# A change to a kernel

A Trainium2 kernel in raw Bass. Each change is traced through the code before it is run; then its result is given, and at the end why.

## The inputs

From the reference program:

~~~python
D_MODEL = 1024
BATCH = 1
SEQ = 1024
DEPTH = 2
DEC_BATCH = 8
DEC_SEQ = 1
PAST_LEN = 8192
PAGE_SIZE = 128
N_EVEN = (DEPTH + 1) // 2
N_ODD = DEPTH // 2
CHUNK = 64
EPS = 1e-6
NEG = -1e30
A_HEADS = 4
A_DK = 128
A_DV = 128
CONV_W = 4
A_QK = A_HEADS * A_DK
A_V = A_HEADS * A_DV
A_CONV_CH = 2 * A_QK + A_V
B_HEADS = 4
B_DK = 128
B_DV = 128
B_QK = B_HEADS * B_DK
B_V = B_HEADS * B_DV
ROPE_BASE = 10000.0
IN_A = A_CONV_CH + 2 * A_HEADS + A_V + 2 * B_QK + 2 * B_V
MIX_A = A_V + B_V
C_HEADS = 4
C_DK = 128
C_DV = 256
C_QK = C_HEADS * C_DK
C_V = C_HEADS * C_DV
IN_C = 2 * C_QK + 2 * C_V + 2 * C_HEADS
D_FF = 4 * D_MODEL
kernel_name = 'hybrid_gdn_retention_mlstm_step'
~~~

The reference program's inputs, by name, type and shape:

~~~text
x_prompt: float32 [1, 1024, 1024]
x_sample: float32 [8, 1, 1024]
state_conv_a: float32 [1, 8, 3, 1536]
state_delta_a: float32 [1, 8, 4, 128, 128]
state_ret_b: float32 [1, 8, 4, 128, 128]
state_mlstm_C: float32 [1, 8, 4, 128, 256]
state_mlstm_n: float32 [1, 8, 4, 128]
state_mlstm_m: float32 [1, 8, 4]
norm_mix_a: float32 [1, 1024]
w_in_a: float32 [1, 1024, 4104]
w_conv_a: float32 [1, 4, 1536]
a_log: float32 [1, 4]
dt_bias: float32 [1, 4]
gdn_gain: float32 [1, 128]
ret_gain: float32 [1, 128]
w_out_a: float32 [1, 1024, 1024]
norm_mix_c: float32 [1, 1024]
w_in_c: float32 [1, 1024, 3080]
b_gate_c: float32 [1, 8]
mlstm_gain: float32 [1, 256]
w_out_c: float32 [1, 1024, 1024]
norm_ffn: float32 [2, 1024]
w_up: float32 [2, 1024, 4096]
w_down: float32 [2, 4096, 1024]
final_gain: float32 [1024]
~~~

## The kernel

This version passes the check below. Parts that the changes do not touch are left out, as marked.

~~~python
from contextlib import ExitStack, contextmanager
import numpy as np
import concourse.bass as bass
from concourse import mybir
ALU = mybir.AluOpType
ACT = mybir.ActivationFunctionType
F32 = mybir.dt.float32
F32R = mybir.dt.float32r
P = 128
D_MODEL = 1024
SEQ = 1024
NB = 8
TOK = SEQ + NB
NT = 3
TT = TOK // NT
KC = D_MODEL // P
HEADS = 4
DK = 128
C = 128
# ... lines 20 to 23 left out
GROUPS = D_FF // D_MODEL
EPS = 1e-6
PAST_LEN = 8192
ROPE_BASE = 10000.0
# ... lines 28 to 45 stand in the diff
V_CONV = 48
V_M0 = V_CONV + 48
V_N0 = V_M0 + NB
V_HIST = V_N0 + HEADS * NB
V_ALL = V_HIST + 12 * 3 * NB
# ... lines 51 to 54 left out
class Tally:
    def __init__(self, eng, step):
        self.eng, self.step = eng, step
        self.n, self.names, self.last = {}, {}, None
        self.i, self.per = None, {}
# ... lines 60 to 64 left out
    def made(self, sem):
        key = sem.name
        self.n[key] = self.n.get(key, 0) + 1
        self.last = (sem, key)
        self.at = self._value(key)
        return sem, 1
    def stepped(self):
        return self.made(self.step)
    def settle(self):
        self.eng.wait_ge(self.last[0], self.at)
    def awaited(self, sem, by=1):
        key = "w " + sem.name
        self.n[key] = self.n.get(key, 0) + by
        return sem, self._value(key)
# ... lines 79 to 91 left out
def build(nc, io):
    with ExitStack() as ctx:
        def sem(name):
            return ctx.enter_context(nc.semaphore(name))
        base = (nc.sbuf_base + 31) // 32 * 32
        cursor = [base]
        def place(name, shape, dtype=F32, at=None):
            size = int(np.prod(shape[1:])) * 4
            if at is None:
                at = cursor[0]
                cursor[0] += (size + 31) // 32 * 32
            return nc.alloc_sbuf_tensor_at(name, list(shape), dtype, offset=at)
        R = TOK * 4
        raw = [place(f"w_raw{s}", [P, KC, P]) for s in range(2)]
        w_hi = [place(f"w_hi{s}", [P, KC, P], F32R) for s in range(2)]
        w_lo = [place(f"w_lo{s}", [P, KC, P], F32R) for s in range(2)]
        region = []
        ops = []
# ... lines 110 to 113 left out
        H = place("h", [P, KC, TOK])
        MIX = place("mix", [P, KC, TOK], at=h_at)
        extra = cursor[0]
        SSQ = place("ssq", [P, TOK])
        SQT = place("sq_third", [P, TOK])
        consts = place("consts", [P, K_ALL])
        vec = place("vec", [P, V_ALL])
# ... lines 121 to 123 left out
        convo = place("conv_out_rows", [P, 12, 3 + 3 * NB])
# ... lines 125 to 135 left out
        T_third = place("mlp_t", [P, TT], at=extra)
        U_third = place("mlp_u", [P, TT], at=extra + TT * 4)
        slots = []
        for layer in range(2):
# ... lines 140 to 145 stand in the diff
        rows_c = place("gate_rows_c", [P, TOK], at=h_at + 7 * R)
        ident, ones, causal = (consts[:, k:k + P] for k in (K_ID, K_ONE, K_CAUS))
        PJ = ctx.enter_context(nc.psum_tensor("proj", [P, NT, 512], F32))
        MB = [ctx.enter_context(nc.psum_tensor(f"bank{b}", [P, 512], F32)) for b in range(5)]
        w_loaded = [sem("w_loaded0"), sem("w_loaded1")]
# ... lines 151 to 156 stand in the diff
        state_in, state_final, stored = sem("state_in"), sem("state_final"), sem("stored")
        dve_step, act_step = sem("dve_step"), sem("act_step")
        setup_done = sem("setup_done")
        to_act, to_dve, to_pe = sem("to_act"), sem("to_dve"), sem("to_pe")
        act_to_pe = sem("act_to_pe")
        y_done = sem("y_done")
        full = {r: [sem(f"full_{r}{b}") for b in range(5)] for r in ("dve", "act")}
        drained = {r: [sem(f"drained_{r}{b}") for b in range(5)] for r in ("dve", "act")}
        def third(a, tt):
            return a[:, tt * TT:(tt + 1) * TT]
# ... lines 167 to 174 left out
        XR = {"mix0": 24, "xg1": 48, "hid0": 72, "xg2": 168, "mix1": 192, "xg3": 216, "hid1": 240}
        block = ctx.enter_context(nc.Block())
        @block.sync
        def _(sp):
# ... lines 179 to 185 left out
        def _(pool):
            def split(s, loads, done, free):
# ... lines 188 to 192 left out
                nc.gpsimd.tensor_tensor(w_lo[s][:], raw[s][:], w_hi[s][:].bitcast(F32),
                                        ALU.subtract).then_inc(w_split, 1)
# ... lines 195 to 201 left out
        def _(pe):
            n = Tally(pe, None)
            owner = [None] * 5
            def claim(b, reader):
                if owner[b]:
                    pe.wait_ge(drained[owner[b]][b], n.n["f" + owner[b] + str(b)])
                owner[b] = reader
            def publish(ins, b):
# ... lines 210 to 233 stand in the diff
                pe.wait_ge(ssq_added, 21 * (number + 1))
                for tt in range(NT):
                    claim(tt, "act")
                    publish(nc.tensor.matmul(MB[tt][:, 0:TT], ones, third(SSQ, tt), start=True, stop=True), tt)
            def over_partitions(lhs, src, reader):
# ... lines 239 to 241 left out
            def per_chunk(b, reader, half, f):
                claim(b, reader)
                for q in range(4):
                    last = f(MB[b][:, q * C:(q + 1) * C], 4 * half + q)
# ... lines 246 to 252 left out
            def sample_outer(values):
# ... lines 254 to 256 left out
                for j, v in enumerate(values):
                    last = nc.tensor.transpose(MB[4][0:NB, (j + 1) * P:(j + 2) * P], v, ident)
                publish(last, 4)
            def mixer_ab(s, h, delta):
# ... lines 261 to 341 left out
            def mixer_c(s, h):
# ... lines 343 to 363 left out
                for c in range(NC_):
# ... lines 365 to 374 left out
                    last = mm(MB[2][:, c:c + 1], chunk(QKW, c), ones[:, 0:1], False, True)
# ... lines 376 to 378 left out
                    for j, v in enumerate((chunk(V0, c), chunk(V1, c), ones[:, 0:1])):
                        last = mm(MB[3][:, j * P:j * P + v.shape[1]], chunk(Kd, c), v)
# ... lines 381 to 397 left out
                for j in range(2):
                    yield "outer"
                    pe.wait_ge(*n.awaited(to_pe))
                    for half in range(2):
                        claim(half, "dve")
                        publish(mm(MB[half][:], krow[0:NB, :], s[11][0:NB, half * 512:(half + 1) * 512]), half)
                yield "output"
                pe.wait_ge(*n.awaited(act_to_pe))
                for tt in range(NT):
# ... lines 407 to 416 stand in the diff
                for k in range(KC):
                    tile(t0 + 16 * g + k, (t0 + k) % 2, X)
                for k in range(KC):
                    tile(t0 + 16 * g + 8 + k, (t0 + k) % 2, Y, hid + 24 * g if k == 0 else None)
            def rows_turned(rows, count):
                pe.wait_ge(*n.awaited(to_pe))
                for half in range(2):
                    claim(half, "dve")
                    for q in range(4):
                        last = nc.tensor.transpose(MB[half][:, q * count:(q + 1) * count],
# ... lines 427 to 429 left out
            def projections(t0, count, X):
                for t in range(t0, t0 + count):
                    yield from tile_steps(t, t % 2, X)
            def weave(mixer, following, fill):
                for place in mixer:
                    for _ in range(fill[place]):
                        next(following, None)
                for _ in following:
                    pass
            XA, XB = ops
            pe.wait_ge(setup_done, 1)
            pe.wait_ge(consts_in, 32)
            tile(0, 0, XA, 0, first=True)
            norm_finish(0)
            for _ in projections(T_AB, 4, XA):
                pass
# ... lines 446 to 469 stand in the diff
            n = Tally(v, dve_step)
            tt_, ts_, stt = nc.vector.tensor_tensor, nc.vector.tensor_scalar, nc.vector.scalar_tensor_tensor
            def take(b):
                v.wait_ge(*n.awaited(full["dve"][b]))
                return MB[b]
            def done(b):
                return n.made(drained["dve"][b])
            def step(ins):
                ins.then_inc(*n.stepped())
                n.settle()
            def tell(sem):
                n.settle()
                v.sem_inc(*n.made(sem))
            def drain(t, tt, f):
                v.wait_ge(proj_full, 3 * t + tt + 1)
# ... lines 485 to 500 stand in the diff
            def project_steps(t, dst, scale=None):
                def f(ps, tt):
                    if scale is None:
                        return tt_(third(dst, tt), ps, third(rbc, tt), ALU.mult)
                    return stt(third(dst, tt), ps, scale, third(rbc, tt), ALU.mult, ALU.mult)
                for tt in range(NT):
                    drain(t, tt, f)
                    yield
            def projections(s, t0, u, count):
# ... lines 510 to 535 stand in the diff
                        step(nc.vector.tensor_copy(hi, m))
                        tt_(lo, m, hi.bitcast(F32), ALU.subtract).then_inc(x_ready, 1)
            def sample_outer(vm, j, pairs):
                step(tt_(cut(vm[0:NB, 0:NB * P], NB), rep(vrow[0:NB, j * P:(j + 1) * P], NB),
                         spread(consts[0:NB, K_ID:K_ID + NB], P), ALU.mult))
            def mixer_ab(s, h, delta, unit):
                def gate():
                    v.wait_ge(*n.awaited(to_dve))
                    step(stt(MIX[:, unit, :], s[16][:], 1.0, s[3][:], ALU.add, ALU.mult))
                def conv(x):
                    blk = x * HEADS + h
                    src, dst = s[x], s[4 + x]
# ... lines 548 to 561 left out
                if delta:
# ... lines 563 to 568 left out
                    for c in range(NC_):
                        last = ts_(chunk(s[11], c), chunk(s[7], c), gcol[:, c, h:h + 1], 0.0, ALU.subtract, ALU.min)
# ... lines 571 to 729 left out
            def mixer_c(s, h):
# ... lines 731 to 829 left out
                for half in range(2):
                    ps = take(2 + half)
                    for x in (12, 14):
                        o = chunk(s[x], 4 * half, 4)
                        last = tt_(o, o, ps[:], ALU.mult)
# ... lines 835 to 843 left out
            def mlp(t0, X, Y, number, gain, Xn):
                def up(t, c):
                    for tt in range(NT):
                        drain(t, tt, lambda ps, tt: tt_(T_third[:], ps, third(rbc, tt), ALU.mult))
                        v.wait_ge(proj_drained, 3 * t + tt + 1)
                        step(stt(U_third[:], T_third[:], 0.0, T_third[:], ALU.max, ALU.mult))
                        hi, lo = (y[:, c, tt * TT:(tt + 1) * TT] for y in Y)
                        step(nc.vector.tensor_copy(hi, U_third[:]))
                        tt_(lo, U_third[:], hi.bitcast(F32), ALU.subtract).then_inc(x_ready, 1)
                v.wait_ge(*n.awaited(rbc_ready))
                with n.loop(GROUPS - 1, {dve_step.name: 2 * NT * KC}) as g:
                    for c in range(KC):
                        up(t0 + 16 * g + c, c)
                    for c in range(KC):
                        for tt in range(NT):
                            hh = H[:, c, tt * TT:(tt + 1) * TT]
                            drain(t0 + 16 * g + 8 + c, tt, lambda ps, tt: tt_(hh, hh, ps, ALU.add))
                t1 = t0 + 16 * (GROUPS - 1)
                for c in range(KC):
# ... lines 863 to 869 stand in the diff
            v.wait_ge(consts_in, 32)
            for a, m in ((V_CONV, 48), (V_GDN, 4)):
                last = ts_(vec[:, a:a + m], vec[:, a:a + m], 0.5, None, ALU.mult)
            last.then_inc(setup_done, 1)
# ... lines 874 to 880 stand in the diff
            for tt in range(NT):
                v.wait_ge(proj_full, tt + 1)
                step(tt_(s[12][0:HEADS, tt * TT:(tt + 1) * TT], PJ[0:HEADS, tt, 0:TT], rbc[0:HEADS, tt * TT:(tt + 1) * TT], ALU.mult))
                tt_(rows_a[32:36, tt * TT:(tt + 1) * TT], PJ[32:36, tt, 0:TT],
                    rbc[32:36, tt * TT:(tt + 1) * TT], ALU.mult).then_inc(proj_drained, 1)
            v.wait_ge(proj_drained, NT)
            first = projections(s, T_AB, 0, 4)
            a = s[12][0:HEADS, :]
            ts_(a, a, vec[0:HEADS, V_DTB:V_DTB + 1], None, ALU.add).then_inc(*n.made(to_act))
# ... lines 890 to 898 left out
            ts_(rows_a[32:36, :], rows_a[32:36, :], 0.5, 0.5, ALU.mult, ALU.add).then_inc(*n.made(to_pe))
            for _ in first:
                pass
            for half in range(2):
                ps = take(half)
                nc.vector.tensor_copy(gcol[:, 4 * half:4 * half + 4, :], cut(ps[:, 0:4 * 36], 4)).then_inc(*done(half))
            n.settle()
            tell(to_act)
            v.wait_ge(*n.awaited(to_dve))
            step(stt(negbe[:], negbe[:], -1.0, gcol[:, :, 32:36], ALU.mult, ALU.mult))
            v.wait_ge(mask_in, 32)
# ... lines 910 to 920 stand in the diff
            v.wait_ge(h_spilled, 16 * KC)
            step(nc.vector.memset(rows_c[0:100, :], 0.0))
            I, F, B, Mr = (s[j][0:HEADS, :] for j in (12, 13, 14, 15))
            for tt in range(NT):
                v.wait_ge(proj_full, 3 * T_GC + tt + 1)
                step(tt_(I[:, tt * TT:(tt + 1) * TT], PJ[0:HEADS, tt, 0:TT], rbc[0:HEADS, tt * TT:(tt + 1) * TT], ALU.mult))
                tt_(F[:, tt * TT:(tt + 1) * TT], PJ[32:36, tt, 0:TT], rbc[32:36, tt * TT:(tt + 1) * TT],
                    ALU.mult).then_inc(proj_drained, 1)
            all_drained(T_GC)
            first = projections(s, T_C, 0, 6)
            step(ts_(I, I, vec[0:HEADS, V_BI:V_BI + 1], None, ALU.add))
            ts_(F, F, vec[0:HEADS, V_BF:V_BF + 1], None, ALU.add).then_inc(*n.made(to_act))
# ... lines 933 to 951 left out
            tt_(rows_c[96:100, :], I, B, ALU.subtract).then_inc(*n.made(to_pe))
# ... lines 953 to 956 left out
            for half in range(2):
                ps = take(half)
                nc.vector.tensor_copy(gcol[:, 4 * half:4 * half + 4, HEADS:2 * HEADS], cut(ps[:, 0:400], 4)[:, :, 64:68])
                nc.vector.tensor_copy(gcol[:, 4 * half:4 * half + 4, 0:HEADS],
                                      cut(ps[:, 0:400], 4)[:, :, 96:100]).then_inc(*done(half))
            tell(to_act)
            v.wait_ge(*n.awaited(to_dve))
            v.wait_ge(stored, n.awaited(stored, 48)[1])
# ... lines 965 to 975 stand in the diff
                stt(H[:, c, :], H[:, c, :], vcol(V_GAIN["final"] + c), rbc[:], ALU.mult, ALU.mult).then_inc(y_done, 1)
        @block.scalar
        def _(a):
# ... lines 979 to 981 left out
            def take(b):
                a.wait_ge(*n.awaited(full["act"][b]))
                return MB[b]
            def done(b):
                return n.made(drained["act"][b])
            def step(ins):
                ins.then_inc(*n.stepped())
                n.settle()
            def tell(sem):
                n.settle()
                a.sem_inc(*n.made(sem))
            def rsqrt_of_banks(dst, scale, sig):
                for tt in range(NT):
                    ps = take(tt)
# ... lines 996 to 1018 stand in the diff
                        ps = take(tt)
                        act(third(s[8], tt), ps[:, 0:TT], ACT.Copy).then_inc(*done(tt))
                act(s[16][:], s[3][:], ACT.Tanh, scale=0.5).then_inc(*n.made(to_dve))
                if delta:
                    a.wait_ge(*n.awaited(to_act))
                    act(s[10][:], s[4][:], ACT.Tanh).then_inc(*n.made(to_dve))
                    a.wait_ge(*n.awaited(to_act))
                    act(s[7][:], s[7][:], ACT.Exp)
                    act(s[11][:, 0:SEQ], s[11][:, 0:SEQ], ACT.Exp).then_inc(*n.made(to_dve))
                    a.wait_ge(*n.awaited(to_act))
                    act(s[10][:], s[4][:], ACT.Square).then_inc(*n.made(act_to_pe))
                    a.wait_ge(*n.awaited(to_act))
                    act(s[12][:], s[5][:], ACT.Tanh).then_inc(*n.made(to_dve))
                    a.wait_ge(*n.awaited(to_act))
                    act(s[12][:], s[5][:], ACT.Square).then_inc(*n.made(act_to_pe))
                    a.wait_ge(*n.awaited(to_act))
                    act(s[13][:], s[6][:], ACT.Tanh).then_inc(*n.made(to_dve))
                    nc.scalar.preload_act_table_set(LNEXP)
                    for sq in (10, 12):
                        rsqrt_of_banks(s[sq], 1.0, to_dve)
                    OT = s[6]
                else:
                    for x in range(2):
                        rot = s[(12, 14)[x]]
                        act(rot[0:64, :], s[x][64:128, :], ACT.Copy)
                        act(rot[64:128, :], s[x][0:64, :], ACT.Copy).then_inc(*n.made(to_dve))
                    OT = s[11]
                for c in range(NC_):
# ... lines 1047 to 1060 stand in the diff
                last.then_inc(*n.made(to_dve))
                a.wait_ge(*n.awaited(to_act))
                act(s[11][:, 0:SEQ], s[11][:, 0:SEQ], ACT.Exp)
                for j in (8, 10):
                    act(small[:, j * NB:(j + 1) * NB], small[:, j * NB:(j + 1) * NB], ACT.Exp)
                for tt in range(NT):
                    ps = take(tt)
                    act(third(s[6], tt), ps[:, 0:TT], ACT.Exp).then_inc(*done(tt))
                n.settle()
                tell(to_dve)
                for c in range(NC_):
                    for j, x in enumerate((12, 14)):
# ... lines 1073 to 1078 stand in the diff
                store(io["p_n"][h], S[:, 2 * P:2 * P + 1])
                store(io["s_n"][h], vec[:, V_N0 + h * NB:V_N0 + (h + 1) * NB])
                a.wait_ge(*n.awaited(to_act))
                act(s[10][:], s[12][:], ACT.Square)
                act(s[11][:], s[14][:], ACT.Square).then_inc(*n.made(act_to_pe))
                nc.scalar.preload_act_table_set(LNEXP)
                rsqrt_of_banks(s[10], 1.0 / (2 * P), to_dve)
            a.dma_start(consts[:], io["consts"]).then_inc(consts_in, 16)
            a.dma_start(vec[:], io["vec"]).then_inc(consts_in, 16)
            for c in range(KC):
# ... lines 1089 to 1098 stand in the diff
            a.wait_ge(mask_in, 16)
            a.dma_start(levels[:], io["levels"].rearrange("p (l m) -> p l m", l=LEVELS)).then_inc(mask_in, 16)
            s = slots[0]
            a.wait_ge(*n.awaited(to_act))
# ... lines 1103 to 1107 left out
            act(rows_a[32:36, :], rows_a[32:36, :], ACT.Tanh, scale=0.5).then_inc(*n.made(to_dve))
            a.wait_ge(*n.awaited(to_act))
            act(negbe[:], gcol[:, :, 0:HEADS], ACT.Exp).then_inc(*n.made(to_dve))
            for u in range(2 * HEADS):
                if u == HEADS:
                    a.wait_ge(proj_drained, 3 * (T_AB + 4 * u))
# ... lines 1114 to 1127 stand in the diff
            s = slots[1]
            a.dma_start(s[11][0:HEADS, :], io["scan_mask"]).then_inc(mask_in, 16)
            a.wait_ge(*n.awaited(to_act))
# ... lines 1131 to 1133 left out
            act(t, t, ACT.Ln, bias=eps[0:HEADS, 1:2]).then_inc(*n.made(to_dve))
            a.wait_ge(*n.awaited(to_act))
            store(io["p_m"], s[15][0:HEADS, SEQ - 1:SEQ])
            store(io["s_m"], s[15][0:HEADS, SEQ:TOK])
# ... lines 1138 to 1146 stand in the diff
                a.dma_start(io["y"][c], H[:, c, :]).then_inc(stored, 16)
            total = 16 * (2 * 2 * HEADS + 1 + 2 + 4 * HEADS + KC)
            a.wait_ge(stored, total)
            a.wait_ge(h_spilled, 16 * KC)
def shape_constants():
    f = np.float32
    i = np.arange(P)
    consts = np.zeros((P, K_ALL), f)
    consts[:, K_ID:K_ID + P] = np.eye(P)
# ... lines 1156 to 1182 left out
def kernel(x_prompt, x_sample, state_conv_a, state_delta_a, state_ret_b, state_mlstm_C, state_mlstm_n, state_mlstm_m,
# ... lines 1184 to 1187 left out
    def arr(a):
        return np.asarray(a)
    f = np.float32
    def tiles_of(w, rows, cols):
        w = arr(w)[rows:rows + D_MODEL]
        return [w[:, c:c + P].reshape(KC, P, P).transpose(1, 0, 2) for c in cols]
# ... lines 1194 to 1198 left out
    def mlp_tiles(layer):
        out = []
        for g in range(GROUPS):
# ... lines 1202 to 1219 stand in the diff
    for name, a in (("mix_a", arr(norm_mix_a)[0]), ("ffn0", arr(norm_ffn)[0]), ("mix_c", arr(norm_mix_c)[0]),
                    ("ffn1", arr(norm_ffn)[1]), ("final", arr(final_gain))):
        vec[:, V_GAIN[name]:V_GAIN[name] + KC] = a.reshape(KC, P).T
    vec[:, V_GDN] = arr(gdn_gain)[0]
# ... lines 1224 to 1245 left out
    io = {k: nc.dram_tensor(k, a.shape, F32, kind="ExternalInput").ap() for k, a in ins.items()}
    io.update({k: nc.dram_tensor(k, s, F32, kind="ExternalOutput").ap() for k, s in outs.items()})
    io["h_spill"] = nc.dram_tensor("h_spill", (KC, P, TOK), F32, kind="Internal").ap()
# ... lines 1249 to 1260 left out
    return tuple(np.ascontiguousarray(o) for o in out)
~~~

## The check

Each version is built for the chip and then run in the instruction-level simulator with its race detector on. The run must end, and the outputs must be finite and agree with the reference within bounds. A version can fail by a data race, a semaphore race, a deadlock, NaN or inf, wrong values, a read of memory that it has not written, or a refusal by the build. The simulator fills memory that was never written with NaN and refuses most reads of bytes that still belong to an earlier tile. The race detector takes semaphore waits and drains, with what follows from them, as order. Queue order serves between TensorE's matmuls and transposes, except in the row-tile case below; on another engine it does not order a compute instruction's write after an earlier compute instruction's read, whatever the distance. It also counts as data races, when nothing orders them, two engines on one PSUM bank and 32-partition quadrant, reads included; two matmuls from different row tiles of one tiling mode into one bank and quadrant; and two Pool instructions in which different Q7 cores both read or both write the same 16 partitions, the cores being counted from each operand's start partition. A wait on an engine's compute instruction covers its earlier compute instructions. Most reads of SBUF or PSUM bytes last written under another tensor's name are refused, padding included.

## Change 1, to the kernel above

~~~diff
--- before.py
+++ after.py
@@ -28,18 +28,24 @@
 QSCALE = DK ** -0.5
 T_AB = 1
 T_OUTA = T_AB + 2 * HEADS * 4
-T_MLP0 = T_OUTA + KC
+T_MLP0 = T_OUTA + KC + 1
 T_GC = T_MLP0 + GROUPS * 2 * KC
 T_C = T_GC + 1
 T_OUTC = T_C + HEADS * 6
-T_MLP1 = T_OUTC + KC
+T_MLP1 = T_OUTC + KC + 1
 TILES = T_MLP1 + GROUPS * 2 * KC
+KTAIL = (1, 2)
+PARTIAL = ((3, 0, 1, 2), (4, 5, 2, 3))
+ORDER = ((3, 4, 0, 5, 1, 6, 2, 7), (4, 0, 5, 6, 2, 1, 3, 7))
+IN_TURN = tuple(range(KC))
 DELTA_FILL = {"conv q": 20, "conv k": 16, "conv v": 14, "norm": 2, "operands": 8, "level": 0, "scan": 1,
               "state": 1, "residual": 1, "values": 0, "sample": 2, "rows": 2, "outer": 4, "output": 6}
 RETENTION_FILL = {"gate": 5, "rope q": 10, "rope k": 10, "operands": 8, "scan": 8,
                   "state": 4, "sample": 4, "rows": 5, "outer": 6, "output": 8}
 MLSTM_FILL = {"gate 0": 12, "gate 1": 8, "operands": 8, "scan": 10,
               "state": 6, "den": 4, "sample": 8, "rows": 8, "outer": 10, "output": 14}
+MLSTM_LAST_FILL = {"gate 0": 4, "gate 1": 4, "operands": 6, "scan": 6,
+                   "state": 3, "den": 3, "sample": 3, "rows": 4, "outer": 6, "output": 13}
 V_GAIN = {"mix_a": 0, "ffn0": 8, "mix_c": 16, "ffn1": 24, "final": 32}
 V_GDN, V_RET, V_ML = 40, 41, 42
 V_DTB, V_ALOG, V_BI, V_BF = 44, 45, 46, 47
@@ -140,6 +146,10 @@
             r0 = region[1 - layer]
             slots.append([place(f"s{layer}_{i}", [P, TOK], at=r0 + i * R) for i in range(16)]
                          + [place(f"s{layer}_{16 + i}", [P, TOK], at=extra + i * R) for i in range(2)])
+        tail_w = [(place("tail_hi0", [P, 4, P], F32R, at=region[1] + 15 * R),
+                   place("tail_lo0", [P, 4, P], F32R, at=region[1] + 15 * R + 4 * P * 4)),
+                  (place("tail_hi1", [P, 8, P], F32R, at=region[0] + 7 * R),
+                   place("tail_lo1", [P, 8, P], F32R, at=region[0] + 15 * R))]
         ss_c = place("sample_C", [P, NB, 2 * P], at=region[0] + 8 * R)
         levels = place("levels", [P, LEVELS, P], at=h_at + 6 * R)
         rows_a = place("gate_rows_a", [P, TOK], at=h_at + 7 * R)
@@ -151,6 +161,7 @@
         w_hi_done, w_split = sem("w_hi_done"), sem("w_split")
         proj_full, proj_drained = sem("proj_full"), sem("proj_drained")
         x_ready = sem("x_ready")
+        mix_hi, h_added = sem("mix_hi"), sem("h_added")
         sq_made, ssq_added, rbc_ready = sem("sq_made"), sem("ssq_added"), sem("rbc_ready")
         consts_in, h_in = sem("consts_in"), [sem(f"h_in{i}") for i in range(KC)]
         h_spilled, mask_in, bconst_in = sem("h_spilled"), sem("mask_in"), sem("bconst_in")
@@ -210,24 +221,24 @@
                 key = "f" + owner[b] + str(b)
                 n.n[key] = n.n.get(key, 0) + 1
                 ins.then_inc(full[owner[b]][b], 1)
-            def tile(t, slot, X, ready=None, first=False):
-                for _ in tile_steps(t, slot, X, ready, first):
+            def tile(t, slot, X, ready=None, first=False, order=IN_TURN):
+                for _ in tile_steps(t, slot, X, ready, first, order):
                     pass
-            def tile_steps(t, slot, X, ready=None, first=False):
+            def tile_steps(t, slot, X, ready=None, first=False, order=IN_TURN):
                 hi, lo = X
                 pe.wait_ge(w_split, t + 1)
                 for tt in range(NT):
                     if not first:
                         pe.wait_ge(proj_drained, 3 * t + tt - 2)
-                    for k in range(KC):
+                    for at, k in enumerate(order):
                         if ready is not None:
-                            pe.wait_ge(x_ready, ready + 3 * k + tt + 1)
+                            pe.wait_ge(x_ready, ready + 3 * at + tt + 1)
                         for j, (w, x) in enumerate(((w_hi, hi), (w_hi, lo), (w_lo, hi))):
                             last = nc.tensor.matmul(PJ[:, tt, 0:TT], w[slot][:, k, :],
                                                     x[:, k, tt * TT:(tt + 1) * TT],
-                                                    start=(k == 0 and j == 0),
-                                                    stop=(k == KC - 1 and j == 2))
-                        if k == KC - 1:
+                                                    start=(at == 0 and j == 0),
+                                                    stop=(at == len(order) - 1 and j == 2))
+                        if at == len(order) - 1:
                             last.then_inc(proj_full, 1)
                         yield
             def norm_finish(number):
@@ -407,10 +418,36 @@
                     claim(tt, "act")
                     mm(MB[tt][:, 0:TT], ones, third(s[10], tt), True, False)
                     publish(mm(MB[tt][:, 0:TT], ones, third(s[11], tt), False, True), tt)
-            def mlp(t0, X, Y, ready, hid):
+            def out_partial(layer, t0, X, ready):
+                pe.wait_ge(proj_drained, 3 * t0 + 3)
+                pe.sem_inc(proj_full, 3)
+                for j in range(4):
+                    t = t0 + 1 + j
+                    yield from tile_steps(t, t % 2, X, ready if j == 0 else None,
+                                          order=IN_TURN[:KC - KTAIL[layer]])
+            def out_rest(layer, t0, X, ready):
+                hi, lo = X
+                thi, tlo = tail_w[layer]
+                t, kt = t0 + 5, KTAIL[layer]
+                pe.wait_ge(x_ready, ready + 3 * KC)
+                for chunk_ in ORDER[layer]:
+                    if chunk_ not in PARTIAL[layer]:
+                        tile(t, t % 2, X)
+                        t += 1
+                        continue
+                    n0 = PARTIAL[layer].index(chunk_)
+                    for tt in range(NT):
+                        claim(tt, "dve")
+                        for k in range(kt):
+                            for j, (w, x) in enumerate(((thi, hi), (thi, lo), (tlo, hi))):
+                                last = nc.tensor.matmul(MB[tt][:, 0:TT], w[:, k * 4 + n0, :],
+                                                        x[:, KC - kt + k, tt * TT:(tt + 1) * TT],
+                                                        start=(k == 0 and j == 0), stop=(k == kt - 1 and j == 2))
+                        publish(last, tt)
+            def mlp(t0, X, Y, ready, hid, order):
                 with n.loop(GROUPS - 1, {}) as g:
                     for k in range(KC):
-                        tile(t0 + 16 * g + k, (t0 + k) % 2, X, ready if k == 0 else None)
+                        tile(t0 + 16 * g + k, (t0 + k) % 2, X, ready if k == 0 else None, order=order)
                     for k in range(KC):
                         tile(t0 + 16 * g + 8 + k, (t0 + k) % 2, Y, hid + 24 * g if k == 0 else None)
                 g = GROUPS - 1
@@ -446,24 +483,24 @@
             rows_turned(rows_a, 36)
             for u in range(2 * HEADS):
                 mixer = mixer_ab(slots[0], u % HEADS, u < HEADS)
-                following = projections(T_AB + 4 * u + 4, 4 if u < 2 * HEADS - 1 else 0, XA)
+                following = (projections(T_AB + 4 * u + 4, 4, XA) if u < 2 * HEADS - 1
+                             else out_partial(0, T_OUTA, XA, XR["mix0"]))
                 weave(mixer, following, DELTA_FILL if u < HEADS else RETENTION_FILL)
-            for k in range(KC):
-                tile(T_OUTA + k, (T_OUTA + k) % 2, XA, XR["mix0"] if k == 0 else None)
+            out_rest(0, T_OUTA, XA, XR["mix0"])
             norm_finish(1)
-            mlp(T_MLP0, XB, XA, XR["xg1"], XR["hid0"])
+            mlp(T_MLP0, XB, XA, XR["xg1"], XR["hid0"], ORDER[0])
             tile(T_GC, T_GC % 2, XB, XR["xg2"])
             norm_finish(2)
             for _ in projections(T_C, 6, XB):
                 pass
             rows_turned(rows_c, 100)
             for u in range(HEADS):
-                following = projections(T_C + 6 * u + 6, 6 if u < HEADS - 1 else 0, XB)
-                weave(mixer_c(slots[1], u), following, MLSTM_FILL)
-            for k in range(KC):
-                tile(T_OUTC + k, (T_OUTC + k) % 2, XB, XR["mix1"] if k == 0 else None)
+                following = (projections(T_C + 6 * u + 6, 6, XB) if u < HEADS - 1
+                             else out_partial(1, T_OUTC, XB, XR["mix1"]))
+                weave(mixer_c(slots[1], u), following, MLSTM_FILL if u < HEADS - 1 else MLSTM_LAST_FILL)
+            out_rest(1, T_OUTC, XB, XR["mix1"])
             norm_finish(3)
-            mlp(T_MLP1, XA, XB, XR["xg3"], XR["hid1"])
+            mlp(T_MLP1, XA, XB, XR["xg3"], XR["hid1"], ORDER[1])
             norm_finish(4)
         @block.vector
         def _(v):
@@ -485,16 +522,20 @@
                 f(PJ[:, tt, 0:TT], tt).then_inc(proj_drained, 1)
             def vcol(k):
                 return vec[:, k:k + 1]
-            def norm_chunk(c, tt, number, gain, X):
+            def norm_chunk(c, at, tt, number, gain, X, hi_by_act=False):
                 hh = H[:, c, tt * TT:(tt + 1) * TT]
+                if hi_by_act:
+                    v.wait_ge(*n.awaited(sq_made))
                 if X is not None:
                     hi, lo = (x[:, c, tt * TT:(tt + 1) * TT] for x in X)
-                    step(ts_(hi, hh, vcol(gain + c), None, ALU.mult))
+                    if not hi_by_act:
+                        step(ts_(hi, hh, vcol(gain + c), None, ALU.mult))
                     stt(lo, hh, vcol(gain + c), hi.bitcast(F32), ALU.mult, ALU.subtract).then_inc(x_ready, 1)
-                v.wait_ge(*n.awaited(sq_made))
-                if c:
+                if not hi_by_act:
+                    v.wait_ge(*n.awaited(sq_made))
+                if at:
                     tt_(third(SSQ, tt), third(SSQ, tt), third(SQT, tt), ALU.add).then_inc(ssq_added, 1)
-                    v.wait_ge(ssq_added, 21 * number + 3 * (c - 1) + tt + 1)
+                    v.wait_ge(ssq_added, 21 * number + 3 * (at - 1) + tt + 1)
             def project(t, dst, scale=None):
                 for _ in project_steps(t, dst, scale):
                     pass
@@ -510,26 +551,59 @@
                 order = (3, 0, 1, 2) if count == 4 else (4, 5, 2, 3, 0, 1)
                 for j in range(count):
                     yield from project_steps(t0 + count * u + j, s[order[j]], QSCALE if (count, order[j]) == (6, 1) else None)
-            def weave(mixer, following, fill):
+            def weave(mixer, following, fill, per=KC):
                 steps = 0
                 for place in mixer:
-                    for _ in range((steps + fill[place]) // KC - steps // KC):
+                    for _ in range((steps + fill[place]) // per - steps // per):
                         next(following, None)
                     steps += fill[place]
                 for _ in following:
                     pass
             def all_drained(t):
                 v.wait_ge(proj_drained, 3 * t + 3)
-            def residual(t0, c, number, gain, X, reload=False, wait=True):
-                if reload:
-                    v.wait_ge(h_in[c], 16 * reload)
+            def residual(t, c, at, number, gain, X):
                 for tt in range(NT):
                     hh = H[:, c, tt * TT:(tt + 1) * TT]
-                    drain(t0 + c, tt, lambda ps, tt: tt_(hh, hh, ps, ALU.add))
-                    v.wait_ge(proj_drained, 3 * (t0 + c) + tt + 1)
-                    norm_chunk(c, tt, number, gain, X)
-            def mix_split(X, t_last):
-                for c in range(KC):
+                    drain(t, tt, lambda ps, tt: tt_(hh, hh, ps, ALU.add))
+                    v.wait_ge(proj_drained, 3 * t + tt + 1)
+                    norm_chunk(c, at, tt, number, gain, X)
+            def out_start(layer, t0, X):
+                for c in range(KC - KTAIL[layer]):
+                    v.wait_ge(*n.awaited(mix_hi))
+                    for tt in range(NT):
+                        hi, lo = (x[:, c, tt * TT:(tt + 1) * TT] for x in X)
+                        tt_(lo, MIX[:, c, tt * TT:(tt + 1) * TT], hi.bitcast(F32), ALU.subtract).then_inc(x_ready, 1)
+                    if c == 0:
+                        v.wait_ge(w_split, t0 + 1)
+                        m = 4 * KTAIL[layer]
+                        for dst, src in zip(tail_w[layer], (w_hi, w_lo)):
+                            last = nc.vector.tensor_copy(dst[:], src[t0 % 2][:, 0:m, :].bitcast(F32))
+                        step(last)
+                        v.sem_inc(proj_drained, 3)
+            def out_partial(s, layer, t0):
+                for j in range(4):
+                    dst = s[PARTIAL[layer][j]]
+                    for tt in range(NT):
+                        drain(t0 + 1 + j, tt, lambda ps, tt: nc.vector.tensor_copy(third(dst, tt), ps))
+                        yield
+            def out_rest(s, layer, t0, number, gain, X, loads):
+                t = t0 + 5
+                for at, c in enumerate(ORDER[layer]):
+                    v.wait_ge(h_in[c], 16 * loads)
+                    if c not in PARTIAL[layer]:
+                        residual(t, c, at, number, gain, X)
+                        t += 1
+                        continue
+                    for tt in range(NT):
+                        ps = take(tt)
+                        hh, part = H[:, c, tt * TT:(tt + 1) * TT], third(s[c], tt)
+                        tt_(part, part, ps[:, 0:TT], ALU.add).then_inc(*done(tt))
+                        n.settle()
+                        tt_(hh, hh, part, ALU.add).then_inc(*n.made(h_added))
+                        n.settle()
+                        norm_chunk(c, at, tt, number, gain, X)
+            def mix_split(X, layer):
+                for c in range(KC - KTAIL[layer], KC):
                     for tt in range(NT):
                         hi, lo = (x[:, c, tt * TT:(tt + 1) * TT] for x in X)
                         m = MIX[:, c, tt * TT:(tt + 1) * TT]
@@ -863,7 +937,7 @@
                     up(t1 + c, c)
                 v.wait_ge(x_ready, XR["hid0" if number == 2 else "hid1"] + 24 * GROUPS)
                 for c in range(KC):
-                    residual(t1 + 8, c, number, gain, Xn)
+                    residual(t1 + 8 + c, c, c, number, gain, Xn)
             XA, XB = ops
             nc.vector.memset(eps[:, 0:1], EPS)
             nc.vector.memset(eps[:, 1:2], 1.0)
@@ -874,7 +948,7 @@
             for c in range(KC):
                 v.wait_ge(h_in[c], 16)
                 for tt in range(NT):
-                    norm_chunk(c, tt, 0, V_GAIN["mix_a"], XA)
+                    norm_chunk(c, c, tt, 0, V_GAIN["mix_a"], XA, hi_by_act=True)
             s = slots[0]
             step(nc.vector.memset(rows_a[0:36, :], 0.0))
             v.wait_ge(*n.awaited(rbc_ready))
@@ -910,11 +984,14 @@
             for u in range(2 * HEADS):
                 all_drained(T_AB + 4 * u + 3)
                 tell(to_act)
-                following = projections(s, T_AB, u + 1, 4) if u < 2 * HEADS - 1 else iter(())
-                weave(mixer_ab(s, u % HEADS, u < HEADS, u), following, DELTA_FILL if u < HEADS else RETENTION_FILL)
-            mix_split(XA, T_OUTA - 1)
-            for c in range(KC):
-                residual(T_OUTA, c, 1, V_GAIN["ffn0"], XB, reload=2)
+                mixer = mixer_ab(s, u % HEADS, u < HEADS, u)
+                if u < 2 * HEADS - 1:
+                    weave(mixer, projections(s, T_AB, u + 1, 4), DELTA_FILL if u < HEADS else RETENTION_FILL)
+                else:
+                    out_start(0, T_OUTA, XA)
+                    weave(mixer, out_partial(s, 0, T_OUTA), RETENTION_FILL, KC - KTAIL[0])
+            mix_split(XA, 0)
+            out_rest(s, 0, T_OUTA, 1, V_GAIN["ffn0"], XB, 2)
             mlp(T_MLP0, XB, XA, 2, V_GAIN["mix_c"], XB)
             s = slots[1]
             v.wait_ge(*n.awaited(rbc_ready))
@@ -965,11 +1042,13 @@
             for u in range(HEADS):
                 all_drained(T_C + 6 * u + 5)
                 tell(to_act)
-                following = projections(s, T_C, u + 1, 6) if u < HEADS - 1 else iter(())
-                weave(mixer_c(s, u), following, MLSTM_FILL)
-            mix_split(XB, T_OUTC - 1)
-            for c in range(KC):
-                residual(T_OUTC, c, 3, V_GAIN["ffn1"], XA, reload=3)
+                if u < HEADS - 1:
+                    weave(mixer_c(s, u), projections(s, T_C, u + 1, 6), MLSTM_FILL)
+                else:
+                    out_start(1, T_OUTC, XB)
+                    weave(mixer_c(s, u), out_partial(s, 1, T_OUTC), MLSTM_LAST_FILL, KC - KTAIL[1])
+            mix_split(XB, 1)
+            out_rest(s, 1, T_OUTC, 3, V_GAIN["ffn1"], XA, 3)
             mlp(T_MLP1, XA, XB, 4, V_GAIN["final"], None)
             v.wait_ge(*n.awaited(rbc_ready))
             for c in range(KC):
@@ -996,23 +1075,38 @@
                     act(third(dst, tt), ps[:, 0:TT], ACT.Ln, bias=eps[:, 0:1], scale=scale).then_inc(*done(tt))
                 n.settle()
                 act(dst[:], dst[:], ACT.Exp, scale=-0.5).then_inc(*n.made(sig))
-            def squares(c, tt, number):
+            def squares(c, at, tt, number):
                 hh = H[:, c, tt * TT:(tt + 1) * TT]
-                if c >= 2:
-                    a.wait_ge(ssq_added, 21 * number + 3 * (c - 2) + tt + 1)
-                act(third(SQT if c else SSQ, tt), hh, ACT.Square).then_inc(sq_made, 1)
-            def norm_of(t0, number, after=None):
-                for c in range(KC):
+                if at >= 2:
+                    a.wait_ge(ssq_added, 21 * number + 3 * (at - 2) + tt + 1)
+                act(third(SQT if at else SSQ, tt), hh, ACT.Square).then_inc(sq_made, 1)
+            def norm_of(t0, number, after=None, layer=None):
+                t = t0
+                for at, c in enumerate(IN_TURN if layer is None else ORDER[layer]):
+                    partial = layer is not None and c in PARTIAL[layer]
                     for tt in range(NT):
-                        a.wait_ge(proj_drained, 3 * (t0 + c) + tt + 1)
-                        squares(c, tt, number)
+                        if partial:
+                            a.wait_ge(*n.awaited(h_added))
+                        else:
+                            a.wait_ge(proj_drained, 3 * t + tt + 1)
+                        squares(c, at, tt, number)
+                    t += not partial
                     if after:
                         after(c)
                 rsqrt_of_banks(rbc, 1.0 / D_MODEL, rbc_ready)
             def store(dst, src):
                 a.dma_start(dst, src).then_inc(stored, 16)
-            def mixer_ab(s, h, delta):
+            def mix_high(layer, X):
+                for c in range(KC - KTAIL[layer]):
+                    act(X[0][:, c, :], MIX[:, c, :], ACT.Copy).then_inc(mix_hi, 1)
+            def reload(src, base, chunks):
+                for c in chunks:
+                    a.wait_ge(x_ready, base + 3 * c + 3)
+                    a.dma_start(H[:, c, :], src[c]).then_inc(h_in[c], 16)
+            def mixer_ab(s, h, delta, start=None, midway=None):
                 a.wait_ge(*n.awaited(to_act))
+                if start:
+                    start()
                 a.dma_start(s[9][:, 0:NB * P], io["state_a" if delta else "state_b"][h]).then_inc(state_in, 16)
                 if delta:
                     for tt in range(NT):
@@ -1047,14 +1141,18 @@
                     ps = take(2)
                     act(chunk(OT, c), ps[:, 0:C], ACT.Copy).then_inc(*done(2))
                 n.settle()
+                if midway:
+                    midway()
                 a.wait_ge(*n.awaited(to_act))
                 store(io["s_state_a" if delta else "s_state_b"][h], s[9][:, 0:NB * P])
                 store(io["p_state_a" if delta else "p_state_b"][h], S[:, 0:P])
                 act(s[12][:], OT[:], ACT.Square).then_inc(*n.made(act_to_pe))
                 nc.scalar.preload_act_table_set(LNEXP)
                 rsqrt_of_banks(s[12], 1.0 / DK, to_dve)
-            def mixer_c(s, h):
+            def mixer_c(s, h, start=None, midway=None):
                 a.wait_ge(*n.awaited(to_act))
+                if start:
+                    start()
                 a.dma_start(ss_c[:], io["state_c"][h].rearrange("p (b v) -> p b v", b=NB)).then_inc(state_in, 16)
                 for j in range(2):
                     last = act(s[16 + j][:], s[4 + j][:], ACT.Tanh, scale=0.5)
@@ -1073,6 +1171,8 @@
                         ps = take(j)
                         act(chunk(s[x], c), ps[:, 0:C], ACT.Copy).then_inc(*done(j))
                 tell(to_dve)
+                if midway:
+                    midway()
                 a.wait_ge(*n.awaited(to_act))
                 store(io["s_state_c"][h].rearrange("p (b v) -> p b v", b=NB), ss_c[:])
                 store(io["p_state_c"][h], S[:, 0:2 * P])
@@ -1089,10 +1189,13 @@
                 a.dma_start(H[:, c, :], io["x"][c]).then_inc(h_in[c], 16)
             a.dma_start(slots[0][11][0:HEADS, :], io["scan_mask"]).then_inc(mask_in, 16)
             a.wait_ge(setup_done, 1)
+            XH = ops[0][0]
             for c in range(KC):
                 a.wait_ge(h_in[c], 16)
                 for tt in range(NT):
-                    squares(c, tt, 0)
+                    act(XH[:, c, tt * TT:(tt + 1) * TT], H[:, c, tt * TT:(tt + 1) * TT], ACT.Copy,
+                        scale=vec[:, V_GAIN["mix_a"] + c:V_GAIN["mix_a"] + c + 1])
+                    squares(c, c, tt, 0)
             nc.scalar.preload_act_table_set(LNEXP)
             rsqrt_of_banks(rbc, 1.0 / D_MODEL, rbc_ready)
             a.wait_ge(x_ready, 24)
@@ -1114,14 +1217,14 @@
                     a.dma_start(s[4][:], io["cos"]).then_inc(bconst_in, 16)
                     a.dma_start(s[5][:], io["sin"]).then_inc(bconst_in, 16)
                     a.dma_start(s[8][:, 0:8 * P], io["retention"]).then_inc(bconst_in, 16)
-                mixer_ab(s, u % HEADS, u < HEADS)
-            def reload(src, base):
-                for c in range(KC):
-                    a.wait_ge(x_ready, base + 3 * c + 3)
-                    a.dma_start(H[:, c, :], src[c]).then_inc(h_in[c], 16)
-            reload(io["x"], XR["mix0"])
+                if u < 2 * HEADS - 1:
+                    mixer_ab(s, u % HEADS, u < HEADS)
+                else:
+                    mixer_ab(s, u % HEADS, False, lambda: mix_high(0, ops[0]),
+                             lambda: reload(io["x"], XR["mix0"], [c for c in ORDER[0] if c < KC - KTAIL[0]]))
             store(io["conv_rows"], convo[:].rearrange("p a b -> p (a b)"))
-            norm_of(T_OUTA, 1)
+            reload(io["x"], XR["mix0"], range(KC - KTAIL[0], KC))
+            norm_of(T_OUTA + 5, 1, layer=0)
             def spill(c):
                 a.dma_start(io["h_spill"][c], H[:, c, :]).then_inc(h_spilled, 16)
             norm_of(T_MLP0 + 16 * (GROUPS - 1) + 8, 2, spill)
@@ -1138,9 +1241,13 @@
             a.wait_ge(*n.awaited(to_act))
             act(gcol[:, :, HEADS:2 * HEADS], gcol[:, :, HEADS:2 * HEADS], ACT.Exp).then_inc(*n.made(to_dve))
             for u in range(HEADS):
-                mixer_c(s, u)
-            reload(io["h_spill"], XR["mix1"])
-            norm_of(T_OUTC, 3)
+                if u < HEADS - 1:
+                    mixer_c(s, u)
+                else:
+                    mixer_c(s, u, lambda: mix_high(1, ops[1]),
+                            lambda: reload(io["h_spill"], XR["mix1"], [c for c in ORDER[1] if c < KC - KTAIL[1]]))
+            reload(io["h_spill"], XR["mix1"], range(KC - KTAIL[1], KC))
+            norm_of(T_OUTC + 5, 3, layer=1)
             norm_of(T_MLP1 + 16 * (GROUPS - 1) + 8, 4)
             for c in range(KC):
                 a.wait_ge(y_done, c + 1)
@@ -1202,18 +1309,26 @@
             out += tiles_of(w_up[layer], 0, range(g * D_MODEL, (g + 1) * D_MODEL, P))
             out += tiles_of(w_down[layer], g * D_MODEL, range(0, D_MODEL, P))
         return out
+    def out_tiles(w, layer):
+        tail = np.zeros((P, KC, P), f)
+        for k in range(KTAIL[layer]):
+            for j, c in enumerate(PARTIAL[layer]):
+                r = (KC - KTAIL[layer] + k) * P
+                tail[:, 4 * k + j] = w[r:r + P, c * P:(c + 1) * P]
+        full = [c for c in ORDER[layer] if c not in PARTIAL[layer]]
+        return [tail] + tiles_of(w, 0, [c * P for c in (*PARTIAL[layer], *full)])
     wa, wc = arr(w_in_a)[0], arr(w_in_c)[0]
     tiles = [gate_tile(wa, 1536, 1540)]
     for h in range(HEADS):
         tiles += tiles_of(wa, 0, [1544 + h * P, h * P, 512 + h * P, 1024 + h * P])
     for h in range(HEADS):
         tiles += tiles_of(wa, 0, [3592 + h * P, 2056 + h * P, 2568 + h * P, 3080 + h * P])
-    tiles += tiles_of(arr(w_out_a)[0], 0, range(0, D_MODEL, P)) + mlp_tiles(0)
+    tiles += out_tiles(arr(w_out_a)[0], 0) + mlp_tiles(0)
     tiles += [gate_tile(wc, 3072, 3076)]
     for h in range(HEADS):
         tiles += tiles_of(wc, 0, [2048 + 2 * h * P, 2048 + (2 * h + 1) * P, 1024 + 2 * h * P, 1024 + (2 * h + 1) * P,
                                   h * P, 512 + h * P])
-    tiles += tiles_of(arr(w_out_c)[0], 0, range(0, D_MODEL, P)) + mlp_tiles(1)
+    tiles += out_tiles(arr(w_out_c)[0], 1) + mlp_tiles(1)
     assert len(tiles) == TILES
     w_all = np.stack(tiles).reshape(TILES, P, KC * P)
     vec = np.zeros((P, V_ALL), f)
~~~

### Trace

1. Hunks in order.
- Constants: two extra weight tiles, plus KTAIL, PARTIAL, ORDER and a fill table.
- `tail_w`: placed over slot 15 (layer 0) and slots 7 and 15 (layer 1). New semaphores `mix_hi` and `h_added`.
- TensorE: `tile_steps` takes an order; `out_partial`, `out_rest` and an MLP order are added.
- VectorE: `norm_chunk` position and `hi_by_act`; `weave` gets `per`; `out_start`, `out_partial`, `out_rest`; a shorter `mix_split`.
- ScalarE: `norm_of` by order, `mix_high`, split `reload`, the hi half of the first norm.
- Host: `out_tiles`.

2. Tile numbers. T_OUTA = 1+32 = 33 and T_MLP0 = 42. T_GC = 106, T_C = 107, T_OUTC = 131, T_MLP1 = 140, TILES = 204. `out_tiles` gives one tail tile, four partial and four full, which is 9 = KC+1. The total is 1+32+9+64+1+24+9+64 = 204, so the assert holds. TensorE, VectorE and ScalarE all start full tiles at t0+5. Full chunks run 4,5,6,7 in layer 0 and 0,6,1,7 in layer 1, the order of the list `full`. The weight loader is left out; the count stays even.

3. Tail shapes and bytes. R = 1032*4 = 4128. `tail_hi0` and `tail_lo0` take 2048 bytes each, 4096 in slot 15. In layer 1 each tail takes 4096 in its own slot. The copy takes `src[t0 % 2][:, 0:m, :]` with m = 4 or 8, matching dst. The host writes `tail[:, 4 * k + j]` and TensorE reads `w[:, k * 4 + n0, :]`: the same index. Rows (KC-KTAIL+k)*P pair with x chunk KC-kt+k.

4. Does the dummy tile keep its semaphores straight? Tile 32 leaves proj_full and proj_drained at 99. VectorE passes `all_drained(32)`, waits w_split >= 34, copies from slot 1, settles, then `v.sem_inc(proj_drained, 3)` gives 102. TensorE waits for 102, then `pe.sem_inc(proj_full, 3)` gives 102. A sequencer increment may overtake engine work, but the 99 matmul increments were already seen by VectorE, and the copy was settled. Tile 34 waits proj_drained 100 to 102 and its drains wait proj_full 103 to 105. The counts agree.

5. Can the start of the last unit block? VectorE does `tell(to_act)`, then waits `mix_hi`. ScalarE takes to_act and runs `start()` first, giving 7 increments. VectorE needs 7 and adds 21 to x_ready (24 to 45). TensorE's first partial tile has order 0..6 and needs at most 24+18+3 = 45. No later mixer result is needed, so no cycle appears. Layer 1: 192+18 = 210, and `mix_split` brings 216.

6. Is writing XA hi early safe? All projections of XA were drained before to_act. MIX chunks 0..6 were finished by units 0..6; in layer 1 chunks 0..5 by heads 0..2. Unit 7 writes only MIX 7. `mix_split` then writes chunk 7 of XA, which the partial tiles never read.

7. H reload over MIX. ScalarE midway waits `base + 3 * c + 3`; VectorE's lo subtraction, itself after mix_hi, gives that count. So both reads of MIX chunk c precede the DMA, and chunks 7 (or 6, 7) come after the mixer. VectorE waits h_in at 32 or 48, matching the second and third load. `levels` and `rows_a` lie at chunks 6 and 7, and chunk 6 was already MIX.

8. Weaving. TensorE gives 7 yields per third, VectorE one drain per 7. After F steps TensorE may have begun third F//7, needing drain F//7-3, and VectorE has made F//7 drains. At layer 0's "rope q", F = 15: 2 drains against 1 before. Is s[3] overwritten too soon? The previous divisor 8 already overwrote its first third at that same place, while `gate` reads the whole slot. Third 3 (s[0]) arrives at "operands" under both divisors (28 against 32, with F 25 to 33). The later ones, s[1] and s[2], move earlier; the mixer body there is left out. If scan and state alternate per chunk, the old 96 fell mid-scan with all of s[2] overwritten, which suggests it was free. For layer 1, F is 4, 8, 14: drains 0, 1, 2 against 1, 2, 3 before, so no drain is earlier there.

9. Do partial sums survive the norm's output? The slots of layer 0 lie on region[1], and the following operand appears to use that region (its placement is left out). With hi at slots 0..7 and lo at 8..15, chunk c's hi covers s[c]. `part` is read and settled by `tt_(hh, hh, part, ALU.add)` before `norm_chunk` writes that third. PARTIAL uses s[3],s[0],s[1],s[2], and layer 1 s[4],s[5],s[2],s[3], each consumed at its own chunk. Full chunks 4,5,6 and 0,6,1 touch none of the partial slots. Chunk 7 would overwrite slots 7 and 15, which hold the tails; it is last in both ORDERs, after VectorE has taken the last tail matmul's bank.

10. Is slot 15 or 7 used by the last mixer between the copy and the tail matmuls? Those mixer lines are left out. Printed retention lines use 3, 4, 5, 8, 9, 11, 12, 14, 16. Printed mLSTM lines use 4, 5, 6, 10, 11, 12, 14, 16, 17 and `ss_c` on 8 and 9. None names 7 or 15. This remains unseen.

11. PSUM. `claim(tt, "dve")` waits the last owner's drain; MB[0..2] get groups of 3 or 6 matmuls with start on the first. `publish` and `take` are paired, 12 per layer. VectorE reads only one PSUM input. `norm_finish` then claims them for ScalarE after VectorE's drains.

12. Norm counts. x_ready, sq_made and ssq_added all follow position `at`, and TensorE waits `ready + 3 * at + tt + 1` with the same ORDER. ScalarE uses h_added for partial chunks, made after the H addition; 12 increments meet 12 waits. Its full chunks use proj_drained from t0+5. SQT reuse waits 21*number+3*(at-2)+tt+1, which VectorE reaches.

13. First norm. ScalarE writes `XH` then the square; VectorE waits sq_made, which covers the earlier Copy, before reading hi. x_ready passes this to TensorE. The gain operand is [128,1], read after setup_done, itself after consts_in. The Trainium skill's ScalarE page ("ScalarE: Activation LUTs") allows such a pointer scale; it names no exception for Copy.

14. Stores. The sequence of `store` calls is unchanged and no store is added, so totals stay. The wait that protects s[9] and `ss_c` from the norm's lo half is left out, but lo chunks 0 and 1 still come after the mixer.

15. Weighing: no printed line yields a fault. The riskiest access is the tail copy in slots 15 and 7 under a running mixer; its lifetime end is closed by chunk 7 standing last in ORDER, its middle rests on omitted lines. The forecast is that the version passes.

Verdict before the run: it passes the check (chance of passing: 77 in 100).

### Result

The version failed with a semaphore race.

~~~text
SemaphoreRace: DVE (I-16768) waits for semaphore $126 stored >= 256, which can be met by Activation (I-20588) (incremented it to 240), Activation (I-20589) (incremented it to 256) and also by Activation (I-20589) (incremented it to 256), Activation (I-20600) (incremented it to 272): on hardware the wait may pass after either.
~~~

## Trying a fix

VectorE waits for `stored` 256: eight layer-0 units with two stores each, 16 per store. I-20588 and I-20589 bring 240 and 256. I-20600, reaching 272, is the seventeenth store, `conv_rows`. It is ordered neither after the wait nor after I-20589, so its increment may stand in for an awaited one. Formerly the whole `reload` preceded it and waited for `x_ready` counts that VectorE made in `mix_split`, after the mixer holding (likely) the left-out wait. The change moved chunks 0 to 6 to `midway` and put chunk 7's reload after the store. Step 14 checked only the stores' sequence and totals. A repair must order `conv_rows` after the wait; placing it behind chunk 7's reload restores that. Layer 1's next stores, `y`, follow `y_done`.

~~~diff
--- before.py
+++ after.py
@@ -1223,6 +1223,6 @@
                     mixer_ab(s, u % HEADS, False, lambda: mix_high(0, ops[0]),
                              lambda: reload(io["x"], XR["mix0"], [c for c in ORDER[0] if c < KC - KTAIL[0]]))
+            reload(io["x"], XR["mix0"], range(KC - KTAIL[0], KC))
             store(io["conv_rows"], convo[:].rearrange("p a b -> p (a b)"))
-            reload(io["x"], XR["mix0"], range(KC - KTAIL[0], KC))
             norm_of(T_OUTA + 5, 1, layer=0)
             def spill(c):
~~~

Chunk 7's reload waits for `x_ready` 24 + 21 + 3 = 48, which VectorE reaches only in `mix_split`, after the mixer and its wait for 256. The `conv_rows` increment then follows that wait. The store count and later totals stay the same, and VectorE needs no `conv_rows` completion before `mix_split`, so no cycle arises. The remaining risk is a hidden fault in the left-out mixer lines, chiefly the tails in slots 15 and 7. A pass is likely. Chance of passing: 83 in 100.

The patched version passed the check.

The run confirms that ordering `conv_rows` after the wait removes the race; the patched version was not run on a chip. The patch cures the fault, giving up the early issue of `conv_rows` beside the end of the mixer. "Step 14 checked only the stores' sequence and totals" is false: the step also names "The wait that protects s[9] and `ss_c`". The try guessed that the left-out wait is in the mixer. "A repair must order `conv_rows` after the wait" is too narrow: ordering its increment after the increments that the wait counts would also do.

## Why change 1 failed

An increment that a wait does not count is safe when ordered after the wait, or after the increments that it counts; issue order on ScalarE gives neither. The Trainium skill's DMA page gives the hardware reason: up to 16 engines finish independently. On a chip the wait could pass while one DMA engine has yet to read its share of a state store's source; whether `s_state_b` or `p_state_b` is then damaged depends on left-out lines and was not run.

The trace in hindsight. Step 14 is true in its words but stops short: "The sequence of `store` calls is unchanged and no store is added, so totals stay." The count is right (688 before and after). It was assumed that an equal order of stores keeps each intermediate threshold safe, but what holds each store behind the waits was never listed.

Step 7 had already found that VectorE's lo subtraction meets the midway waits, and step 5 places that work, in `out_start`, ahead of any later mixer result. Joined to step 14, that leaves only the waits at the end of ScalarE's mixer in front of the seventeenth store, and the message shows that they do not hold it behind the wait for 256. The printed `n.awaited(stored, 48)` points by subtraction to such a wait: 304 less 48 is 256.

Step 1 reduced the ScalarE hunk to "split `reload`" and missed the changed place of the store. Step 15's "no printed line yields a fault" was therefore false, and it placed the main risk at the tail copy, which neither run reported; the patched version passed with that copy unchanged. Step 10's list of printed retention slots also omits s[0] and s[1], which the `rot` copies read; its point about slots 7 and 15 is unaffected.

To carry over. When a change alters what orders an increment on a shared semaphore, here a DMA's completion, check every intermediate threshold on that semaphore, not only the total: each increment that a wait does not count and that may stand in for one that it counts must be ordered after that wait, or after the increments that it counts.
